# A change to a kernel

A Trainium2 kernel in Tile. Each change is traced through the code before it is run; then its result is given, and at the end why.

## The inputs

From the reference program:

~~~python
D_MODEL = 1024
BATCH = 1
SEQ = 1024
DEPTH = 1
DEC_BATCH = 8
DEC_SEQ = 8
PAST_LEN = 8192
PAGE_SIZE = 128
HEAD_DIM = 64
N_RET_HEADS = 8
RET_WIDTH = N_RET_HEADS * HEAD_DIM
N_SWA_HEADS = 8
N_SWA_KV = 2
SWA_GROUP = N_SWA_HEADS // N_SWA_KV
SWA_WIDTH = N_SWA_HEADS * HEAD_DIM
SWA_KV_WIDTH = N_SWA_KV * HEAD_DIM
MIX_WIDTH = RET_WIDTH + SWA_WIDTH
IN_WIDTH = 4 * RET_WIDTH + SWA_WIDTH + 2 * SWA_KV_WIDTH
D_FF = 4 * D_MODEL
WINDOW = 128
RET_CHUNK = 128
EPS = 1e-6
NEG_INF = -1e30
kernel_name = "hymba_retention_swa_sink_decode_step"
_drawn_inputs = setup_inputs
def setup_inputs(seed: int = 0) -> dict:
    key = jax.random.key(seed)
    ks = jax.random.split(key, 14)
    wb = min(WINDOW, PAST_LEN)
    f32 = jnp.float32
    return {
        "x_prompt": jax.random.normal(ks[0], (BATCH, SEQ, D_MODEL), f32),
        "x_sample": jax.random.normal(ks[1], (DEC_BATCH, DEC_SEQ, D_MODEL), f32),
        "state_ret": 0.5 * jax.random.normal(ks[2], (DEC_BATCH, N_RET_HEADS, HEAD_DIM, HEAD_DIM), f32),
        "cache_swa_k": jax.random.normal(ks[3], (DEC_BATCH, wb, N_SWA_KV, HEAD_DIM), f32),
        "cache_swa_v": jax.random.normal(ks[4], (DEC_BATCH, wb, N_SWA_KV, HEAD_DIM), f32),
        "norm_mix_gain": 1.0 + 0.02 * jax.random.normal(ks[5], (D_MODEL,), f32),
        "w_in": jax.random.normal(ks[6], (D_MODEL, IN_WIDTH), f32) * D_MODEL ** -0.5,
        "q_norm_gain": 1.0 + 0.02 * jax.random.normal(ks[7], (HEAD_DIM,), f32),
        "k_norm_gain": 1.0 + 0.02 * jax.random.normal(ks[8], (HEAD_DIM,), f32),
        "attn_sinks": jax.random.normal(ks[9], (N_SWA_HEADS,), f32),
        "w_out": jax.random.normal(ks[10], (MIX_WIDTH, D_MODEL), f32) * MIX_WIDTH ** -0.5,
        "norm_ffn_gain": 1.0 + 0.02 * jax.random.normal(ks[11], (D_MODEL,), f32),
        "w_up": jax.random.normal(ks[12], (D_MODEL, D_FF), f32) * D_MODEL ** -0.5,
        "w_down": jax.random.normal(ks[13], (D_FF, D_MODEL), f32) * D_FF ** -0.5,
    }
def setup_inputs(seed=0):
    import zlib
    import numpy as np
    out = dict(_drawn_inputs(seed))
    spreads = {}
    factors = {'q_norm_gain': 8.0, 'k_norm_gain': 2.961, 'norm_ffn_gain': 3.255, 'attn_sinks': 8.0}
    for name, (base, spread) in spreads.items():
        noise = np.random.default_rng([zlib.crc32(name.encode()), seed]).standard_normal(out[name].shape)
        drawn = base * np.exp(spread * noise) if base else spread * noise
        out[name] = __import__('jax').numpy.asarray(drawn.astype(out[name].dtype))
    for name, factor in factors.items():
        out[name] = (out[name] * factor).astype(out[name].dtype)
    return out
~~~

## The kernel

This version passes the check below. Parts that the changes do not touch are left out, as marked.

~~~python
from contextlib import ExitStack
import numpy as np
import concourse.bass as bass
import concourse.tile as tile
from concourse import mybir
from concourse._compat import with_exitstack
F32 = mybir.dt.float32
F32R = mybir.dt.float32r
AF = mybir.ActivationFunctionType
ALU = mybir.AluOpType
AX = mybir.AxisListType
PSUM = bass.MemoryType.PSUM
DRAM = bass.MemoryType.DRAM
TC_KW = {"schedule_with_timeline_sim": True}
P = 128
WARM = 18
T = 1088
NB = 8
Q = 272
CH = ((0, 384), (384, 384), (768, 320))
EPS = 1e-6
def tok_tile(t):
    off = 960 if t == 8 else t * 128
    c = min(off // 384, 2)
    return off, c, off - CH[c][0]
@with_exitstack
def hymba_layer(ctx: ExitStack, tc: tile.TileContext, a: dict, o: dict):
    nc = tc.nc
    const = ctx.enter_context(tc.tile_pool(name="const", bufs=1))
    front = ExitStack()
    slots = front.enter_context(tc.tile_pool(name="slots", bufs=1))
    proj = ExitStack()
    hnp = proj.enter_context(tc.tile_pool(name="hn", bufs=1, side="right", reuse_waits="tile"))
    ring = proj.enter_context(tc.tile_pool(name="ring", bufs=2, side="right", reuse_waits="tile"))
    scratch = ctx.enter_context(tc.tile_pool(name="scratch", bufs=1, space=DRAM))
    def slot(i, dt, name):
        return slots.tile([P, 3072], dt, tag=f"s{i}", name=name)
    def slot3(i, dt, name, cw):
        return slot(i, dt, name)[:, : 8 * cw].rearrange("p (k n) -> p k n", k=8)
    def hn_tile(x, c, cw):
        t_ = hnp.tile([P, 8 * cw], F32R, tag=f"hn{x}{c}", name=f"hn{x}{c}")
        return t_.rearrange("p (k n) -> p k n", k=8)
    def cload(name):
        t_ = const.tile(list(a[name].shape), F32, name="c_" + name)
        nc.sync.dma_start(t_, a[name])
        return t_
    def wload(src, kk, name, lo_eng="p", parts=2, after=()):
        hi = ring.tile([P, 2048], F32R, tag="whi", name=name + "_hi")
        lo = ring.tile([P, 2048], F32R, tag="wlo", name=name + "_lo")
        n = 2048 // parts
        after = list(after)
        for h in range(2):
            raw = ring.tile([P, 1024], F32, tag="raw", name=f"{name}_raw{h}", bufs=3)
            for q in range(0, 1024, n):
                nc.sync.dma_start(raw[:, q : q + n], src[:, h * 1024 + q : h * 1024 + q + n])
                if after:
                    load_x(*after.pop(0))
            for q in range(0, 1024, n):
                h_, l_ = (v[:, h * 1024 + q : h * 1024 + q + n] for v in (hi, lo))
                r_ = raw[:, q : q + n]
                nc.scalar.copy(h_, r_)
                eng = nc.vector if lo_eng[(2 * h + q // n) % len(lo_eng)] == "v" else nc.gpsimd
                eng.tensor_tensor(l_, r_, h_.bitcast(F32), ALU.subtract)
        return hi.rearrange("p (k n) -> p k n", k=kk), lo.rearrange("p (k n) -> p k n", k=kk)
    ones = const.tile([P, 64], F32, name="ones")
    nc.vector.memset(ones, 1.0)
    warm = const.tile([P, 1], F32, name="warm")
    nc.scalar.activation(warm, ones[:, 0:1], AF.Silu)
    g_mix = cload("g_mix")
    xs = [slot3(6 + c, F32, f"x{c}", cw) for c, (c0, cw) in enumerate(CH)]
    def load_x(c, k, n):
        c0, cw = CH[c]
        nc.sync.dma_start(
            xs[c][:, k : k + n, :],
            a["xT"][:, 8 * c0 + k * cw : 8 * c0 + (k + n) * cw].rearrange("p (k n) -> p k n", k=n),
        )
# ... lines 77 to 86 left out
    mhalf = const.tile([P, 1], F32, name="mhalf")
    nc.vector.memset(mhalf, -0.5)
    nsinks = const.tile([P, 9], F32, name="nsinks")
    nc.vector.tensor_scalar_mul(nsinks, sinks, -1.0)
    qg8 = const.tile([P, 1], F32, name="qg8")
    nc.vector.tensor_scalar_mul(qg8, qkg[:, 0:1], 0.125)
    halves2 = const.tile([P, 2], F32, name="halves2")
    nc.gpsimd.memset(halves2, 0.0)
    for h in range(2):
        nc.gpsimd.memset(halves2[h * 64 : h * 64 + 64, h : h + 1], 1.0)
    attn = ExitStack()
    nt = attn.enter_context(tc.tile_pool(name="nt", bufs=3))
    qr_d = scratch.tile([P, 4, T], F32, name="qr_d")
    kr_d = scratch.tile([P, 4, T], F32, name="kr_d")
    r_d = scratch.tile([T], F32, name="r_d")
    g_d = scratch.tile([P, 4, T], F32, name="g_d")
    ms_hi_d = scratch.tile([P, 4, T], F32, name="ms_hi_d")
    ms_lo_d = scratch.tile([P, 4, T], F32, name="ms_lo_d")
    mr_hi_d = scratch.tile([P, 4, T], F32, name="mr_hi_d")
    mr_lo_d = scratch.tile([P, 4, T], F32, name="mr_lo_d")
    y_d = scratch.tile([P, 4, 4, 2, Q], F32, name="y_d")
    u_d = [scratch.tile([P, 2, 2, 7, Q], F32, name=f"u_d{g}") for g in range(8)]
    def rsqrt_inplace(ap, n):
        nc.gpsimd.tensor_tensor(ap, ap, mhalf.broadcast_to([P, n]), ALU.pow)
    def split_scaled(src, gain, hi, lo):
        nc.scalar.activation(hi, src, AF.Copy, scale=gain)
        nc.vector.scalar_tensor_tensor(lo, src, gain, hi.bitcast(F32), ALU.mult, ALU.subtract)
    def square_sum(acc, src, k, nm, pool=False):
        cw = src.shape[-1]
        if pool:
            sq = acc if k == 0 else sp.tile([P, 384], F32, tag="qkst", name=f"sq{nm}_{k}")[:, :cw]
            nc.gpsimd.tensor_tensor(sq, src, src, ALU.mult)
            if k:
                nc.gpsimd.tensor_tensor(acc, acc, sq, ALU.add)
            return
        if k == 0:
            nc.scalar.activation(acc, src, AF.Square)
        else:
            sq = nt.tile([P, 512], F32, tag="ntmp", name=f"sq{nm}_{k}")
            nc.scalar.activation(sq[:, :cw], src, AF.Square)
            nc.vector.tensor_tensor(acc, acc, sq[:, :cw], ALU.add)
    def col_sums(out, src, rhs):
        for q in range(0, 128, 32):
            nc.tensor.matmul(out[q : q + 32], src[:, q : q + 32], rhs, start=True, stop=True)
    def inv_rms(acc, offs, rst, nm):
        n = len(offs)
        ps = psB.tile([P, 512], F32, tag="t2", name="psr" + nm)
        for i, r in enumerate(offs):
            col_sums(ps[:, i : i + 1], acc[:, r : r + 128], ones[:, 0:1])
        nc.vector.tensor_scalar(rst, ps[:, :n], 1.0 / 1024.0, EPS, ALU.mult, ALU.add)
        rsqrt_inplace(rst, n)
    def spread(c, rst, rsb):
        c0, cw = CH[c]
        n = min(cw, 1024 - c0) // 128
        nc.sync.dma_start(r_d[c0 : c0 + n * 128].rearrange("(t p) -> p t", p=128), rst[:, :n])
        if c == 2:
            nc.sync.dma_start(r_d[1024:1088].rearrange("(p t) -> p t", t=1), rst[64:128, n : n + 1])
        nc.sync.dma_start(rsb, r_d[c0 : c0 + cw].unsqueeze(0).broadcast_to([P, cw]))
    OFFS = ((0, 128, 256), (0, 128, 256), (0, 128, 192))
    def mm3(ps, lh, ll, rh, rl, first, last, more=False):
        nc.tensor.matmul(ps, lh, rh, start=first, stop=False, skip_group_check=more)
        nc.tensor.matmul(ps, ll, rh, start=False, stop=False, skip_group_check=more)
        nc.tensor.matmul(ps, lh, rl, start=False, stop=last, skip_group_check=more)
    psA = front.enter_context(tc.tile_pool(name="psA", bufs=3, space=PSUM))
    psB = front.enter_context(tc.tile_pool(name="psB", bufs=2, space=PSUM))
    wps = psB.tile([P, 512], F32, tag="t3", name="wps", bufs=1)
    for _ in range(WARM):
# ... lines 154 to 156 left out
    def bank(name):
        pool, tag, n = banks[turn[0] % 8]
        turn[0] += 1
        return pool.tile([P, 512], F32, tag=tag, bufs=n, name=name)
    hn = []
    rst = const.tile([P, 9], F32, name="rst")
    rsb = nt.tile([P, T], F32, tag="rsb", name="rsb", bufs=1)
    for c, (c0, cw) in enumerate(CH):
        hi, lo = hn_tile("h", c, cw), hn_tile("l", c, cw)
        for k in range(8):
            split_scaled(xs[c][:, k, :], g_mix[:, k : k + 1], hi[:, k, :], lo[:, k, :])
        hn.append((hi, lo))
    def proj_tok(t, w, ps):
        _, c, r = tok_tile(t)
        hi, lo = hn[c]
        for k in range(8):
            lh, ll = hi[:, k, r : r + 128], lo[:, k, r : r + 128]
            mm3(ps[:, :256], lh, ll, w[0][:, k, :], w[1][:, k, :], k == 0, k == 7)
        return ps
    sp = attn.enter_context(tc.tile_pool(name="swa", bufs=2))
    def proj_feat(w, j, c, ps):
        cw = CH[c][1]
        for k in range(8):
            lh, ll = (w[i][:, k, j * 128 : j * 128 + 128] for i in range(2))
            mm3(ps[:, :cw], lh, ll, hn[c][0][:, k, :], hn[c][1][:, k, :], k == 0, k == 7)
        return ps
    for c, (c0, cw) in list(enumerate(CH))[:2]:
        for k in range(8):
            square_sum(rsb[:, c0 : c0 + cw], xs[c][:, k, :], k, f"m{c}", c < 2)
# ... lines 186 to 190 left out
    q8 = sp.tile([P, 8, 4, 8], F32, tag="q8", name="q8", bufs=1)
    nc.vector.memset(q8s, 0.0)
    slopes = sp.tile([P, 8], F32, tag="slopes", name="slopes", bufs=1)
    for h in range(8):
        nc.gpsimd.memset(slopes[:, h : h + 1], -(2.0 ** -(h + 1)))
    dtab = sp.tile([P, 256], F32, tag="dtab", name="dtab", bufs=1)
    nslope = sp.tile([P, 1], F32, tag="nslope", name="nslope", bufs=1)
    for d_, s_ in ((dtab, "dtab"), (nslope, "nslope")):
        nc.sync.dma_start(d_, a[s_])
    k8 = sp.tile([P, 192], F32, tag="k8", name="k8", bufs=1)
    v8 = sp.tile([64, 128], F32, tag="v8", name="v8", bufs=1)
    rq = sp.tile([P, 8, 2, 4], F32, tag="rq", name="rq", bufs=1)
    nsl = sp.tile([P, 8, 2, 4], F32, tag="nsl", name="nsl", bufs=1)
    def inv_rms_q(c):
        t_ = slice(3 * c, min(3 * c + 3, 8))
        n = t_.stop - t_.start
        rt8 = rst[:, t_].unsqueeze(2).broadcast_to([P, n, 8])
        rqf, nslf = (v[:, t_].rearrange("p t h j -> p t (h j)") for v in (rq, nsl))
        nc.vector.tensor_tensor(rqf, rqf, rt8, ALU.mult)
        nc.vector.tensor_tensor(rqf, rqf, rt8, ALU.mult)
        nc.vector.tensor_scalar(rqf, rqf, 1.0 / 64.0, EPS, ALU.mult, ALU.add)
        rsqrt_inplace(rq[:, t_].rearrange("p t h j -> p (t h j)"), 8 * n)
        nc.vector.tensor_tensor(rqf, rqf, rt8, ALU.mult)
        nc.vector.reciprocal(nslf, rqf)
        nc.vector.tensor_tensor(nslf, nslf, slopes.unsqueeze(1).broadcast_to([P, n, 8]), ALU.mult)
    def proj_q(blk, w):
        for c, (c0, cw) in enumerate(CH):
            for jj in range(2):
                j = 2 * blk + jj
                ps = proj_feat(w, jj, c, bank("psq"))
                sq = nt.tile([P, 512], F32, tag="ntmp", name="sqq")
# ... lines 222 to 235 left out
                pr = psB.tile([P, 512], F32, tag="t2", name="prq")
# ... lines 237 to 249 left out
    kl = sl8[:, 2048:3072]
    for c, (c0, cw) in enumerate(CH):
        acc = rsb[:, c0 : c0 + cw]
        inv_rms(acc, OFFS[c], rst[:, 3 * c : 3 * c + 3], f"m{c}")
    for c, (c0, cw) in enumerate(CH):
        spread(c, rst[:, 3 * c : 3 * c + 3], rsb[:, c0 : c0 + cw])
    w = wload(a["w_in"][2], 8, "wkv", "v")
    for t in range(9):
        off, c, r0 = tok_tile(t)
        rt = rst[:, t : t + 1]
        ps = proj_tok(t, w, psA.tile([P, 512], F32, tag="mm", name="pst"))
        sq = sp.tile([P, 128], F32, tag="hsq", name="hsq")
        nc.scalar.activation(sq, ps[:, :128], AF.Square, scale=rt)
        r = sp.tile([P, 2], F32, tag="hr", name="hr")
        nc.vector.tensor_reduce(r, sq.rearrange("p (h d) -> p h d", h=2), AX.X, ALU.add)
        nc.vector.tensor_scalar(r, r, 1.0 / 64.0, EPS, ALU.mult, ALU.add)
        rsqrt_inplace(r, 2)
        nc.vector.tensor_scalar(r, r, rt, None, ALU.mult)
        kn = sp.tile([P, 128], F32, tag="kn", name="kn")
        nc.vector.tensor_tensor(
# ... lines 270 to 272 left out
        pt = psB.tile([P, 512], F32, tag="t2", name="ptk")[:, :128]
        nc.tensor.transpose(pt, kn, ident)
        if t < 8:
            cols = slice(t * 128, t * 128 + 128)
            for kv in range(2):
# ... lines 278 to 282 left out
                )
            nc.vector.tensor_scalar(vs[:, t, :], ps[:, 128:256], rt, None, ALU.mult)
        if t == 7:
            nc.vector.tensor_scalar(k8[:, 0:128], pt, qkg[:, 1:2], None, ALU.mult)
        if t == 8:
            nc.vector.tensor_scalar(k8[:, 128:192], pt[:, 64:128], qkg[:, 1:2], None, ALU.mult)
            nc.vector.tensor_scalar(v8, ps[64:128, 128:256], rt[64:128], None, ALU.mult)
    proj_q(1, wload(a["w_in"][1], 8, "wq1", "v"))
    for c_ in range(8):
# ... lines 292 to 295 left out
    pr = psB.tile([P, 512], F32, tag="t2", name="prq8")
# ... lines 297 to 299 left out
    rq8 = sp.tile([P, 8], F32, tag="rq8", name="rq8", bufs=1)
    nsl8 = sp.tile([P, 4], F32, tag="nsl8", name="nsl8", bufs=1)
# ... lines 302 to 314 left out
    def softmax(s, n, sk, nsk, nm, scale=None):
        mx = sp.tile([P, 4], F32, tag="mx", name="mx" + nm)
        nc.vector.tensor_reduce(mx, s, AX.X, ALU.max, negate=True)
        if scale is not None:
            nc.vector.tensor_tensor(mx, mx, scale, ALU.mult)
        nc.vector.tensor_tensor(mx, mx, nsk, ALU.min)
        es = sp.tile([P, 4], F32, tag="es", name="es" + nm)
        nc.vector.tensor_tensor(es, sk, mx, ALU.add)
        ss = sp.tile([P, 4], F32, tag="ss", name="ss" + nm)
# ... lines 324 to 330 left out
        nc.vector.reciprocal(ss, ss)
        nc.gpsimd.tensor_tensor(s, s, ss.unsqueeze(2).broadcast_to([P, 4, n]), ALU.mult)
    def transposed(s, j0, n, nm):
        pp = psB.tile([P, 512], F32, tag="t2", name="pp" + nm)
        for g in range(4):
            nc.tensor.transpose(pp[:n, g * 128 : g * 128 + 128], s[:, g, j0 : j0 + n], ident)
        return pp
    def mix_store(mh, ml, t0, n):
        for d_, m_ in ((ms_hi_d, mh), (ms_lo_d, ml)):
            nc.sync.dma_start(d_[:, :, t0 : t0 + n], m_[:, : 4 * n].bitcast(F32).rearrange("p (g n) -> p g n", g=4))
    def swa_block(c):
        pts = []
        mh = sp.tile([P, 512], F32R, tag="mh", name=f"mh{c}")
        ml = sp.tile([P, 512], F32R, tag="ml", name=f"ml{c}")
        k0 = max(c - 1, 0) * 128
        n = 128 if c == 0 else 256
        for kv in range(2):
# ... lines 348 to 350 left out
            qx = sp.tile([P, 4, 128], F32R, tag="qx", name="qx" + nm)
# ... lines 352 to 354 left out
            st = sp.tile([P, 4, 256], F32, tag="s", name="s" + nm)
            s = st[:, :, 256 - n :]
            for gg in range(2):
                ps = psB.tile([P, 512], F32, tag="t1", name="sc" + nm)
# ... lines 359 to 367 left out
            pt = sp.tile([P, 2, 512], F32, tag="pt", name="pt" + nm)
            for h in halves:
# ... lines 370 to 372 left out
                else:
                    nc.vector.tensor_copy(pt[:, h, :], pp)
            pts.append(pt)
        po = psB.tile([P, 512], F32, tag="t3", bufs=1, name=f"po{c}")
        for h in halves:
# ... lines 378 to 395 left out
    s8 = sp.tile([P, 4, 256], F32, tag="s", name="s8")[:, :, :192]
    for tt in range(2):
        ps = psB.tile([P, 512], F32, tag="t1", name="sc8")
# ... lines 399 to 417 left out
    for h, n in ((0, 128), (1, 64)):
        pp = transposed(s8, h * 128, n, "s")
        pt = nt.tile([P, 512], F32, tag="ntmp", name=f"pt8{h}")
        nc.vector.tensor_copy(pt[:n], pp[:n])
        ptv.append(pt.rearrange("p (t b k r) -> p t b k r", t=4, b=2, k=2))
    po8 = psB.tile([P, 512], F32, tag="t3", bufs=1, name="po8")
    rows = [slice(kv * 64, kv * 64 + 64) for kv in range(2)]
    for kv, p_ in enumerate(rows):
        nc.tensor.matmul(po8[p_, :256], v8[:, p_], ptv[1][0:64, :, :, kv, :], start=True, stop=False)
    for b in range(8):
        for kv, p_ in enumerate(rows):
            nc.tensor.matmul(
                po8[p_, b * 32 : b * 32 + 32], vc[:, b, p_], ptv[0][:, b // 2, b % 2, kv, :], start=False, stop=b == 7
            )
    mh = sp.tile([P, 512], F32R, tag="mh", name="mhs")
    ml = sp.tile([P, 512], F32R, tag="ml", name="mls")
# ... lines 434 to 438 left out
    for blk in range(4):
        w = wload(a["w_in"][3 + blk], 8, f"wqk{blk}")
        dst = qr_d if blk < 2 else kr_d
        for j in range(2):
            m = (blk % 2) * 2 + j
            for c, (c0, cw) in enumerate(CH):
                ps = proj_feat(w, j, c, psA.tile([P, 512], F32, tag="mm", name="psf"))
                st = sp.tile([P, 384], F32, tag="qkst", name="qkst")
                nc.vector.tensor_tensor(st[:, :cw], ps[:, :cw], rsb[:, c0 : c0 + cw], ALU.mult)
                nc.sync.dma_start(dst[:, m, c0 : c0 + cw], st[:, :cw])
    for blk in range(2):
        w = wload(a["w_in"][7 + blk], 8, f"wg{blk}")
        for j in range(2):
            for c, (c0, cw) in enumerate(CH):
                ps = proj_feat(w, j, c, psA.tile([P, 512], F32, tag="mm", name="psg"))
                st = sp.tile([P, 384], F32, tag="qkst", name="gst")[:, :cw]
                nc.vector.tensor_tensor(st, ps[:, :cw], rsb[:, c0 : c0 + cw], ALU.mult)
                nc.scalar.activation(st, st, AF.Silu)
                nc.sync.dma_start(g_d[:, 2 * blk + j, c0 : c0 + cw], st)
    attn.close()
    ret = ExitStack()
    rp = ret.enter_context(tc.tile_pool(name="ret", bufs=2, reuse_waits="tile"))
    def ret_load(t):
        off = tok_tile(t)[0]
        qt, kt = (
            rp.tile([P, 4, 128], F32, tag=n + "8" * (t == 8), name=f"{n}{t}", bufs=1 + (t < 8)) for n in ("qt", "kt")
        )
        nc.sync.dma_start(qt, qr_d[:, :, off : off + 128])
        nc.sync.dma_start(kt, kr_d[:, :, off : off + 128])
        gt = rp.tile([P, 4, 128], F32, tag="gt", name=f"gt{t}", bufs=4)
        nc.sync.dma_start(gt, g_d[:, :, off : off + 128])
        return qt, kt, gt
    loaded8 = ret_load(8)
    w_v = [wload(a["w_in"][9 + i], 8, f"wv{i}") for i in range(2)]
    decs = rp.tile([P, 48], F32, tag="decs", name="decs", bufs=1)
# ... lines 474 to 479 left out
    mixtok8 = rp.tile([P, 512], F32, tag="mixtok8", name="mixtok8", bufs=1)
    state = None
    states = [rp.tile([P, 4, 2, 64], F32, tag=f"state{i}", name=f"state{i}", bufs=1) for i in range(2)]
    for st_ in states:
        nc.gpsimd.memset(st_, 0.0)
    intra = rp.tile([P, 8, 128], F32, tag="intra", name="intra", bufs=1)
    qdec = rp.tile([P, 4, 128], F32, tag="qdec", name="qdec", bufs=1)
# ... lines 487 to 495 left out
    nc.sync.dma_start(qdecS, a["qdecS"])
    nc.gpsimd.memset(sl7b[:, 1280:2304], 0.0)
    nc.vector.tensor_tensor(ident2, ident[:, 0:64], ident[:, 64:128], ALU.add)
    vts = {}
    def value_block(t):
        vt = vts[t] = rp.tile([P, 512], F32, tag="vt", name=f"vtr{t}", bufs=5)
        for i in range(2):
            ps = proj_tok(t, w_v[i], psA.tile([P, 512], F32, tag="mm", name="pst"))
            nc.scalar.activation(vt[:, i * 256 : i * 256 + 256], ps[:, :256], AF.Copy, scale=rst[:, t : t + 1])
    def retention_block(t):
        nonlocal state
        off, _, _ = tok_tile(t)
# ... lines 508 to 511 left out
        if t == 8:
            for hh in range(2):
                ps = psB.tile([P, 512], F32, tag="t1", name="rs" + nm)
# ... lines 515 to 520 left out
                pt = rp.tile([P, 4, 128], F32, tag="rpt", name="rpt" + nm, bufs=3)
# ... lines 522 to 527 left out
        else:
            nc.scalar.copy(kh, kt)
            nc.gpsimd.tensor_tensor(kl, kt, kh.bitcast(F32), ALU.subtract)
            for hh in range(2):
                q_ = slice(hh * 64, hh * 64 + 64)
                nc.scalar.copy(qbh[q_, :, hh, :], qt[q_])
                nc.vector.tensor_tensor(qbl[q_, :, hh, :], qt[q_], qbh[q_, :, hh, :].bitcast(F32), ALU.subtract)
            for i in range(2):
                ps = psB.tile([P, 512], F32, tag="t1", name="rs" + nm)
                for p_ in (2 * i, 2 * i + 1):
                    cc = (p_ % 2) * 256
                    mm3(ps[:, cc : cc + 256], kh[:, p_, :], kl[:, p_, :], qbh[:, p_, :, :], qbl[:, p_, :, :], True, True)
                pt = rp.tile([P, 4, 128], F32, tag="rpt", name="rpt" + nm, bufs=3)
                nc.vector.tensor_tensor(
# ... lines 542 to 544 left out
        pk = psB.tile([P, 512], F32, tag="t2", name="pk" + nm)
        for p_ in range(4):
            nc.tensor.transpose(pk[:, p_ * 128 : p_ * 128 + 128], kt[:, p_, :], ident)
        kd = rp.tile([P, 512], F32, tag="kd", name="kd" + nm, bufs=1)
# ... lines 549 to 555 left out
        po = psB.tile([P, 512], F32, tag="t3", bufs=1, name="ro" + nm)
        for h in range(8):
            for q_ in (slice(64, 128),) if t == 8 else (slice(0, 64), slice(64, 128)):
                nc.tensor.matmul(
                    po[q_, h * 64 : h * 64 + 64], pts[h][rr, q_], vt[rr, h * 64 : h * 64 + 64],
                    start=h == 0, stop=h == 7 and t == 0,
                )
        if t == 8:
            for hh in range(2):
                r_ = slice(hh * 64, hh * 64 + 64)
                nc.gpsimd.tensor_tensor(
                    qdm[r_, :, :, hh, :], qt[r_, :, 64:128].rearrange("p q (b n) -> p q b n", b=4),
                    qdecS[r_].rearrange("p q (b n) -> p q b n", b=4), ALU.mult,
                )
            pc = psB.tile([P, 512], F32, tag="t2", name="pc" + nm)
# ... lines 571 to 585 left out
            for p_ in range(4):
                pu = psB.tile([P, 512], F32, tag="t2", name="pu" + nm)
                for hh in range(2):
                    h = 2 * p_ + hh
                    vx = sl8b[:, 2048 + hh * 512 : 2560 + hh * 512]
                    nc.gpsimd.tensor_tensor(
                        vx[64:128].rearrange("p (b e) -> p b e", b=8),
                        vt[64:128, h * 64 : h * 64 + 64].unsqueeze(1).broadcast_to([64, 8, 64]),
# ... lines 594 to 602 left out
        else:
            if cross:
                qd = rp.tile([P, 4, 128], F32, tag="qd", name="qd" + nm, bufs=1)
                nc.gpsimd.tensor_tensor(qd, qt, qdec, ALU.mult)
                for p_ in range(4):
                    nc.tensor.matmul(
# ... lines 609 to 611 left out
            pu = psB.tile([P, 512], F32, tag="t2", name="pu" + nm)
# ... lines 613 to 634 left out
        sq = rp.tile([P, 512], F32, tag="osq", name="osq" + nm, bufs=1)
        nc.scalar.activation(sq[rr], po[rr], AF.Square)
        r = rp.tile([P, 8], F32, tag="orr", name="orr" + nm)
        nc.vector.tensor_reduce(r[rr], sq[rr].rearrange("p (h d) -> p h d", h=8), AX.X, ALU.add)
        nc.vector.tensor_scalar(r[rr], r[rr], 1.0 / 64.0, EPS, ALU.mult, ALU.add)
        nc.gpsimd.tensor_tensor(r[rr], r[rr], mhalf[rr].broadcast_to([nr, 8]), ALU.pow)
        mt = mixtok8 if t == 8 else rp.tile([P, 512], F32, tag="mt", name="mt" + nm)
        nc.vector.tensor_tensor(
            mt[rr].rearrange("p (h d) -> p h d", h=8), po[rr].rearrange("p (h d) -> p h d", h=8),
            r[rr].unsqueeze(2).broadcast_to([nr, 8, 64]), ALU.mult,
        )
        return mt, gt
    def mix_block(t, mt, gt):
        off, c, r0 = tok_tile(t)
        d0 = 64 if t == 8 else 0
        pm = psB.tile([P, 512], F32, tag="t2", name="pm")
# ... lines 651 to 658 left out
        nc.scalar.copy(hi, g_)
        nc.gpsimd.tensor_tensor(lo, g_, hi.bitcast(F32), ALU.subtract)
        for d_, m_ in ((mr_hi_d, hi), (mr_lo_d, lo)):
            nc.sync.dma_start(d_[:, :, off + d0 : off + 128], m_.bitcast(F32))
    mixb = slot(6, F32R, "mixb").rearrange("p (t i k n) -> p t i k n", t=3, i=2, k=4)
    def pool(name, bufs=1, side=None, space=None):
        kw = {"space": space} if space else {}
        return tc.tile_pool(name=name, bufs=bufs, side=side, reuse_waits="tile", **kw)
    def halve(hi, lo, src, lo_eng):
        nc.scalar.copy(hi, src)
        lo_eng.tensor_tensor(lo, src, hi.bitcast(F32), ALU.subtract)
    def wsplit(src, tag, name, lo_eng):
        w = (mid if tag == "wb" else mw).tile([P, 2, 512], F32R, tag=tag, name=name, bufs=4)
        halve(w[:, 0, :], w[:, 1, :], src, lo_eng)
        return w
    def rawload(src, name, tag="raw", pl=None):
        raw = (pl or mw).tile([P, 1024], F32, tag=tag, name=name, bufs=3)
        nc.sync.dma_start(raw, src)
        return raw
    mix, acc, fs = {}, {}, {}
    def mix_load(s, half, pl):
        for x, d_ in zip("hl", (ms_hi_d, ms_lo_d) if half == "a" else (mr_hi_d, mr_lo_d)):
            t_ = mix[s, half + x] = pl.tile([P, 4, 2, Q], F32R, tag=f"mix{half}{x}", name=f"mix{half}{x}{s}")
            nc.sync.dma_start(
                t_.bitcast(F32).rearrange("p k h n -> p k (h n)"), d_[:, :, 2 * Q * s : 2 * Q * s + 2 * Q]
            )
    def out_proj(s, m, psum):
        raw = rawload(a["w_out"][m], f"wo{s}_{m}_raw")
        w = [wsplit(raw[:, i * 512 : i * 512 + 512], "wa", f"wo{s}_{m}_{i}", nc.vector) for i in range(2)]
        y = om.tile([P, 2, Q], F32, tag="y", name=f"y{s}_{m}", bufs=2)
        nc.sync.dma_start(y.rearrange("p h n -> p (h n)"), a["xY"][:, s, m, :])
        for h in range(2):
            ps = psum()
            for k in (4, 5, 6, 7, 0, 1, 2, 3):
                lh, ll = (w[k // 4][:, i, k % 4 * 128 : k % 4 * 128 + 128] for i in range(2))
                mh, ml = (mix[s, ("r" if k < 4 else "a") + x][:, k % 4, h, :] for x in "hl")
                mm3(ps, lh, ll, mh, ml, k == 4, k == 3)
            nc.vector.tensor_tensor(y[:, h, :], ps, y[:, h, :], ALU.add)
        kk, k2 = m % 4, m // 4
        nc.sync.dma_start(y_d[:, 2 * k2 : 2 * k2 + 2, kk, s, :], y)
        if m > 5 and s == 0:
            f = mx0.tile([P, 2, Q], F32, tag=f"f{m}", name=f"f{s}_{m}")
        else:
            f = om.tile([P, 2, Q], F32, tag=f"f{min(m, 4)}", name=f"f{s}_{m}", bufs=1 + m // 4)
        fs[s, m] = f
        nc.vector.tensor_scalar(f, y, g_ffn[:, m : m + 1], None, ALU.mult)
        if m == 0:
            acc[s] = mw.tile([P, 2, Q], F32, tag="acc", name=f"acc{s}")
# ... lines 707 to 710 left out
    def operands(s, m):
        kk, k2 = m % 4, m // 4
        f = fs[s, m]
        def put(i, src):
            halve(ops[i][s][0][:, kk, :], ops[i][s][1][:, kk, :], src, nc.vector)
        if k2 == 0:
            put(B11, f[:, 0, :])
            nc.gpsimd.tensor_tensor(f[:, 0, :], f[:, 1, :], f[:, 0, :], ALU.subtract)
            put(T1, f[:, 0, :])
        else:
            put(B21, f[:, 0, :])
            put(B22, f[:, 1, :])
            b12, t1 = fs[s, kk][:, 1, :], fs[s, kk][:, 0, :]
            nc.gpsimd.tensor_tensor(t1, f[:, 1, :], t1, ALU.subtract)
            put(T2, t1)
            nc.gpsimd.tensor_tensor(f[:, 0, :], f[:, 0, :], t1, ALU.subtract)
            put(T4, f[:, 0, :])
            nc.gpsimd.tensor_tensor(f[:, 1, :], f[:, 1, :], b12, ALU.subtract)
            put(T3, f[:, 1, :])
    def norm(s):
        ps = psM.tile([P, 512], F32, tag="b", name=f"psr{s}")
        accf = acc[s].rearrange("p h n -> p (h n)")
        for i, r in enumerate((0, 128, 256, 384, 416)):
            col_sums(ps[:, i : i + 1], accf[:, r : r + 128], ones[:, 0:1])
        rf = (rst, nsinks)[s][:, 0:5]
        nc.vector.tensor_scalar(rf, ps[:, :5], 1.0 / 1024.0, EPS, ALU.mult, ALU.add)
        rsqrt_inplace(rf, 5)
        c0 = 2 * Q * s
        nc.sync.dma_start(r_d[c0 : c0 + 512].rearrange("(t p) -> p t", p=128), rf[:, :4])
        nc.sync.dma_start(r_d[c0 + 512 : c0 + 544].rearrange("(p t) -> p t", t=1), rf[96:128, 4:5])
        nc.sync.dma_start(
            rsf[:, s, :, :].rearrange("p h n -> p (h n)"), r_d[c0 : c0 + 544].unsqueeze(0).broadcast_to([P, 544])
        )
# ... lines 744 to 753 left out
    held = {}
    for t in range(5):
        if t < 5:
            value_block(t + 3)
        held[t] = retention_block(t)
        if t:
            mix_block(t - 1, *held[t - 1])
    proj.close()
    mw = ctx.enter_context(pool("mw", side="right"))
    rsf = mw.tile([P, 2, 2, Q], F32, tag="rsf", name="rsf")
    ox = ExitStack()
    om = ox.enter_context(pool("o", side="right"))
    mxA = ox.enter_context(pool("mxA", side="right"))
    mx0x = ExitStack()
    mx0 = mx0x.enter_context(pool("mx0", side="right"))
    mix_load(0, "a", mx0)
    mix_load(1, "a", mxA)
    mix_block(4, *held[4])
    mix_load(0, "r", mx0)
    early = lambda: psA.tile([P, 512], F32, tag="mm", name="pso")[:, :Q]
# ... lines 774 to 779 left out
    for m in (6, 7):
        out_proj(0, m, early)
    ret.close()
    front.close()
    PROD = (1, 2, 6, 5, 7, 4, 3)
    B11, B21, B22, T1, T2, T3, T4 = range(7)
    RIGHT = {1: B11, 2: B21, 3: B22, 4: T4, 5: T1, 6: T2, 7: T3}
    psM = ctx.enter_context(pool("psM", 8, space=PSUM))
    def bank(name):
        return psM.tile([P, 512], F32, tag="b", name=name)[:, :Q]
    opx = ExitStack()
    ops = [[None, None] for _ in range(7)]
    def operand_tiles(s):
        opp = opx.enter_context(pool(f"ops{s}", side="left"))
        for i in PROD:
            ops[RIGHT[i]][s] = [
                opp.tile([P, 4, Q], F32R, tag=f"op{i}{x}", name=f"op{RIGHT[i]}_{s}{x}") for x in "hl"
            ]
    late = lambda: bank("pso")
    operand_tiles(0)
    for m in range(8):
        operands(0, m)
    mx0x.close()
    operand_tiles(1)
    mix_load(1, "r", ox.enter_context(pool("mxR", side="right")))
    for m in range(8):
        out_proj(1, m, late)
        operands(1, m)
        if m == 1:
            norm(0)
    ox.close()
    mid = ctx.enter_context(pool("u", side="right"))
    def left(order, src, name, lo_eng, raw_tag="raw", raw_pool=None, s_tag="S", s_pool=None, tags=("wa", "wb")):
        r1 = rawload(src[:, :1024], f"{name}_r1", raw_tag, raw_pool)
        r2 = rawload(src[:, 1024:], f"{name}_r2", raw_tag, raw_pool)
        a11, a12, a21, a22 = r1[:, :512], r1[:, 512:], r2[:, :512], r2[:, 512:]
        have = {1: a11, 2: a12, 4: a22}
        def comb(i, p_, q_, op):
            t_ = have[i] = (s_pool or mid).tile([P, 512], F32, tag=s_tag, name=f"{name}_s{i}", bufs=4)
            nc.gpsimd.tensor_tensor(t_, p_, q_, op)
        for n, i in enumerate(order):
            if i in (5, 6) and 5 not in have:
                comb(5, a21, a22, ALU.add)
                comb(6, have[5], a11, ALU.subtract)
            if i == 7:
                comb(7, a11, a21, ALU.subtract)
            if i == 3:
                comb(3, a12, have[6], ALU.subtract)
            yield wsplit(have[i], tags[n % len(tags)], f"{name}_w{i}", lo_eng)
    def up(fp):
        gen = left(PROD, a["w_up"][fp], f"wu{fp}", nc.vector)
        x, y, z = ([bank(f"ps{n}{s}") for s in range(2)] for n in "xyz")
        home = {1: (x, True), 2: (y, True), 6: (x, False), 5: (z, True), 7: (x, False), 4: (x, False), 3: (z, False)}
        rt = [mid.tile([P, 7, Q], F32, tag="rt", name=f"rt{fp}_{s}", bufs=2) for s in range(2)]
        held, wait = {}, []
        def tq(n, s):
            return mid.tile([P, Q], F32, tag="tq", name=f"{n}{fp}_{s}", bufs=10)
        def add(n, s, bank_):
            t_ = held[n, s]
            nc.vector.tensor_tensor(t_, t_, bank_, ALU.add)
            return t_
        def act(t_, src, s, h, dst):
            nc.vector.scalar_tensor_tensor(t_, src, 0.0, rsf[:, s, h, :], ALU.max, ALU.mult)
            nc.scalar.activation(dst, t_, AF.Square)
        for i in PROD:
            w = next(gen)
            for s in range(2):
                bk, first = home[i][0][s], home[i][1]
                for k in range(4):
                    lh, ll = (w[:, j, k * 128 : k * 128 + 128] for j in range(2))
                    rh, rl = (ops[RIGHT[i]][s][j][:, k, :] for j in range(2))
                    mm3(bk, lh, ll, rh, rl, first and k == 0, k == 3, not first)
                if i in (1, 6, 7):
                    t_ = held[i, s] = tq(f"m{i}", s)
                    nc.scalar.copy(t_, bk)
                if i == 2:
                    t_ = add(1, s, bk)
                    wait.append((t_, t_, s, 0, rt[s][:, B11, :]))
                    if fp or s == 0:
                        act(*wait.pop())
                    else:
                        norm(1)
                if i == 7:
                    if wait:
                        act(*wait.pop())
                    t_ = add(7, s, z[s])
                    act(t_, t_, s, 1, rt[s][:, B22, :])
                if i == 4:
                    act(tq("v", s), bk, s, 0, rt[s][:, B21, :])
                    held["v", s] = None
                if i == 3:
                    t_ = add(6, s, bk)
                    r12 = mid.tile([P, Q], F32, tag="r12", name=f"r12{fp}_{s}", bufs=2)
                    act(t_, t_, s, 1, r12)
                    r = rt[s]
                    sub = lambda o_, p_, q_: nc.gpsimd.tensor_tensor(o_, p_, q_, ALU.subtract)
                    sub(r[:, T1, :], r12, r[:, B11, :])
                    sub(r[:, T2, :], r[:, B22, :], r[:, T1, :])
                    sub(r[:, T3, :], r[:, B22, :], r12)
                    sub(r[:, T4, :], r[:, B21, :], r[:, T2, :])
                    nc.sync.dma_start(u_d[fp // 2][:, fp % 2, s, :, :], r)
    for fp in range(16):
        up(fp)
    opx.close()
    dn = ctx.enter_context(pool("dn", side="left"))
    DOWN = (1, 6, 7, 4, 5, 3, 2)
    INTO = {1: 0, 6: 1, 7: 3, 4: 2, 5: 3, 3: 1, 2: 0}
    accs, done = {}, set()
    for g in range(8):
        gens = [
            left(DOWN, a["w_down"][2 * g + 1], f"wd{g}b", nc.gpsimd, "rawb", dn, "Sb", dn, ("wb",)),
            left(DOWN, a["w_down"][2 * g], f"wd{g}a", nc.gpsimd, tags=("wa",)),
        ]
        banks = {}
        for i in DOWN:
            ws = [next(gen) for gen in gens][::-1]
            ur = dn.tile([P, 2, 2, Q], F32, tag="ur", name=f"ur{g}_{i}", bufs=2)
            nc.sync.dma_start(ur, u_d[g][:, :, :, RIGHT[i], :])
            uu = [dn.tile([P, 2, 2, Q], F32R, tag=f"u{x}", name=f"u{x}{g}_{i}", bufs=2) for x in "hl"]
            if g == 0 and i == 1:
                for f in range(2):
                    halve(uu[0][:, f], uu[1][:, f], ur[:, f], nc.vector)
            else:
                halve(uu[0], uu[1], ur, nc.vector)
            q_ = INTO[i]
            if q_ not in accs:
                accs[q_] = dn.tile([P, 4, 2, Q], F32, tag=f"a{q_}", name=f"a{q_}")
            first = i in (1, 5, 2)
            for m in range(4):
                for s in range(2):
                    if first:
                        banks[m, s] = bank("psd")
                    ps = banks[m, s]
                    for f in range(2):
                        lh, ll = (ws[f][:, j, m * 128 : m * 128 + 128] for j in range(2))
                        mm3(ps, lh, ll, uu[0][:, f, s, :], uu[1][:, f, s, :], first and f == 0, f == 1, not first)
                    to = accs[q_][:, m, s, :]
                    if (q_, m, s) not in done:
                        done.add((q_, m, s))
                        nc.scalar.copy(to, ps)
                    else:
                        nc.vector.tensor_tensor(to, to, ps, ALU.add)
                if g == 7 and i in (5, 4, 3, 2):
                    nc.sync.dma_start(o["yT"][:, q_, m], accs[q_][:, m])
        for n in range(16):
            if n * 6 // 16 + 1 == g:
                yt = dn.tile([P, 2, Q], F32, tag="yt", name=f"yt{n}", bufs=2)
                nc.sync.dma_start(yt, y_d[:, n // 4, n % 4, :, :])
                to = accs[n // 4][:, n % 4]
                nc.vector.tensor_tensor(to, to, yt, ALU.add)
def _tables():
    f = np.float32
    lg = np.log(f(1.0) - f(2.0) ** (f(-5.0) - np.arange(8, dtype=f))).astype(f)
    i = np.arange(128, dtype=f)
    diff = i[None, :] - i[:, None]
    intra = np.where(diff >= 0, np.exp(lg[:, None, None] * np.maximum(diff, 0)), 0).astype(f) * f(0.125)
    intraP = np.ascontiguousarray(intra.transpose(1, 0, 2))
    intraS = np.zeros((128, 8, 128), f)
    for b in range(8):
        q = slice(64 + 8 * b, 72 + 8 * b)
# ... lines 940 to 943 left out
    qdecS = np.tile(qdecP[:, :, 0:8], (1, 1, 8))
    decs = np.zeros((128, 48), f)
    decs[:, 0:8] = np.exp(lg[None, :] * (f(127.0) - i[:, None])).astype(f) * f(0.125)
    decs[64:, 8:16] = np.tile(np.exp(lg[None, :] * (f(7.0) - i[:8, None])).astype(f) * f(0.125), (8, 1))
# ... lines 948 to 959 left out
    for b2 in range(2):
        for kv in range(2):
            for g in range(4):
                for ii in range(8):
# ... lines 964 to 966 left out
                    for t in range(4):
                        b = 2 * t + b2
                        stab[r, t, :128] = np.where(d < 128, d, big)
                        for jj in range(ii + 1):
                            stab[r, t, 128 + 8 * b + jj] = ii - jj
    return {
        "intraP": intraP, "intraS": intraS, "qdecP": qdecP, "qdecS": qdecS, "decs": decs,
        "dtab": dtab, "stab": stab, "nslope": nslope, "ident": np.eye(128, dtype=f),
    }
_OUTS = {
# ... lines 977 to 979 left out
def _layout(inp):
# ... lines 981 to 987 left out
    def quads(w):
        k, m = w.shape
        w = w.reshape(2, k // 256, 128, 2, m // 2).transpose(2, 3, 0, 1, 4)
        return w.reshape(128, 2 * k * m // 256)
    def kblocks(w, cols):
        return np.stack([w[:, cc].reshape(8, 128, 256).transpose(1, 0, 2).reshape(128, 2048) for cc in cols])
    r = np.arange
    qs_cols = 2048 + np.concatenate([np.concatenate([r(64) + j * 64, r(64) + (j + 4) * 64]) for j in range(4)])
# ... lines 996 to 1000 left out
    ar["w_up"] = np.stack([quads(f["w_up"][:, 256 * i : 256 * i + 256]) for i in range(16)])
    ar["w_down"] = np.stack([quads(f["w_down"][256 * i : 256 * i + 256]) for i in range(16)])
    ar["g_mix"] = f["norm_mix_gain"].reshape(8, 128).T
    ar["g_ffn"] = f["norm_ffn_gain"].reshape(8, 128).T
    ar["qkg"] = np.stack([np.tile(f["q_norm_gain"], 2), np.tile(f["k_norm_gain"], 2)], axis=1)
    sk = f["attn_sinks"]
    ar["sinks"] = np.concatenate([np.tile(sk[None], (128, 1)), np.tile(np.repeat(sk, 8), 2)[:, None]], axis=1)
    ar["kc"] = f["cache_swa_k"].reshape(8, 128, 128).transpose(2, 0, 1)
    ar["vc"] = f["cache_swa_v"].reshape(8, 128, 128).transpose(1, 0, 2)
    ar["s0"] = f["state_ret"].reshape(8, 4, 2, 64, 64).transpose(2, 3, 1, 0, 4).reshape(128, 4, 8, 64)
    return {k: np.ascontiguousarray(v) for k, v in ar.items()}
def _unlayout(r):
    y = r["yT"].reshape(128, 2, 2, 4, 2, Q).transpose(4, 2, 5, 1, 3, 0).reshape(T, 1024)
    st = r["st"].reshape(2, 64, 4, 64).transpose(2, 0, 1, 3).reshape(1, 8, 64, 64)
    kp = r["kp"].T.reshape(1, 128, 2, 64)
    vp = r["vp"].reshape(1, 128, 2, 64)
    s0 = r["s0"].reshape(2, 64, 4, 8, 64).transpose(3, 2, 0, 1, 4).reshape(8, 8, 64, 64)
    kc = r["kc"].transpose(1, 2, 0).reshape(8, 128, 2, 64)
    vc = np.concatenate([r["vc"].transpose(1, 0, 2), r["vc_new"].reshape(8, 8, 128)], axis=1).reshape(8, 128, 2, 64)
    outs = (y[:1024].reshape(1, 1024, 1024), y[1024:].reshape(8, 8, 1024), st, kp, vp, s0, kc, vc)
    return tuple(np.ascontiguousarray(v) for v in outs)
def kernel(**inputs):
    import concourse.bacc as _bacc
    from concourse.bass_utils import run_bass_kernel_spmd as _run
    arrays = _layout(inputs)
    nc = _bacc.Bacc("TRN2", target_bir_lowering=False, num_devices=1)
    a = {k: nc.dram_tensor("in_" + k, v.shape, F32, kind="ExternalInput").ap() for k, v in arrays.items()}
    o = {k: nc.dram_tensor("out_" + k, s, F32, kind="ExternalOutput").ap() for k, s in _OUTS.items()}
    with tile.TileContext(nc, **TC_KW) as tc:
        hymba_layer(tc, a, o)
    r = _run(nc, [{"in_" + k: v for k, v in arrays.items()}], core_ids=[0])
    return _unlayout({k: np.asarray(r.results[0]["out_" + k]) for k in _OUTS})
~~~

## The check

Each version is built for the chip and then run in the instruction-level simulator with its race detector on. The run must end, and the outputs must be finite and agree with the reference within bounds. A version can fail by a data race, a semaphore race, a deadlock, NaN or inf, wrong values, a read of memory that it has not written, or a refusal by the build. The simulator fills memory that was never written with NaN and refuses most reads of bytes that still belong to an earlier tile. Tile gives a tile its slot at its first write; tiles of one tag take their slots in the order in which the code first writes them, while other ready work may be reordered; a deadlock over slots is found when the kernel is built.

## Change 1, to the kernel above

~~~diff
--- before.py
+++ after.py
@@ -672,7 +672,7 @@
         halve(w[:, 0, :], w[:, 1, :], src, lo_eng)
         return w
     def rawload(src, name, tag="raw", pl=None):
-        raw = (pl or mw).tile([P, 1024], F32, tag=tag, name=name, bufs=3)
+        raw = (pl or mw).tile([P, 1024], F32, tag=tag, name=name, bufs=6 if tag == "rawb" else 3)
         nc.sync.dma_start(raw, src)
         return raw
     mix, acc, fs = {}, {}, {}
@@ -808,7 +808,9 @@
         if m == 1:
             norm(0)
     ox.close()
-    mid = ctx.enter_context(pool("u", side="right"))
+    mid = ctx.enter_context(pool("w", side="right"))
+    ux = ExitStack()
+    um = ux.enter_context(pool("u", side="right"))
     def left(order, src, name, lo_eng, raw_tag="raw", raw_pool=None, s_tag="S", s_pool=None, tags=("wa", "wb")):
         r1 = rawload(src[:, :1024], f"{name}_r1", raw_tag, raw_pool)
         r2 = rawload(src[:, 1024:], f"{name}_r2", raw_tag, raw_pool)
@@ -830,10 +832,10 @@
         gen = left(PROD, a["w_up"][fp], f"wu{fp}", nc.vector)
         x, y, z = ([bank(f"ps{n}{s}") for s in range(2)] for n in "xyz")
         home = {1: (x, True), 2: (y, True), 6: (x, False), 5: (z, True), 7: (x, False), 4: (x, False), 3: (z, False)}
-        rt = [mid.tile([P, 7, Q], F32, tag="rt", name=f"rt{fp}_{s}", bufs=2) for s in range(2)]
+        rt = [um.tile([P, 7, Q], F32, tag="rt", name=f"rt{fp}_{s}", bufs=2) for s in range(2)]
         held, wait = {}, []
         def tq(n, s):
-            return mid.tile([P, Q], F32, tag="tq", name=f"{n}{fp}_{s}", bufs=10)
+            return um.tile([P, Q], F32, tag="tq", name=f"{n}{fp}_{s}", bufs=10)
         def add(n, s, bank_):
             t_ = held[n, s]
             nc.vector.tensor_tensor(t_, t_, bank_, ALU.add)
@@ -869,7 +871,7 @@
                     held["v", s] = None
                 if i == 3:
                     t_ = add(6, s, bk)
-                    r12 = mid.tile([P, Q], F32, tag="r12", name=f"r12{fp}_{s}", bufs=2)
+                    r12 = um.tile([P, Q], F32, tag="r12", name=f"r12{fp}_{s}", bufs=2)
                     act(t_, t_, s, 1, r12)
                     r = rt[s]
                     sub = lambda o_, p_, q_: nc.gpsimd.tensor_tensor(o_, p_, q_, ALU.subtract)
@@ -881,26 +883,24 @@
     for fp in range(16):
         up(fp)
     opx.close()
+    ux.close()
     dn = ctx.enter_context(pool("dn", side="left"))
     DOWN = (1, 6, 7, 4, 5, 3, 2)
     INTO = {1: 0, 6: 1, 7: 3, 4: 2, 5: 3, 3: 1, 2: 0}
     accs, done = {}, set()
-    for g in range(8):
-        gens = [
-            left(DOWN, a["w_down"][2 * g + 1], f"wd{g}b", nc.gpsimd, "rawb", dn, "Sb", dn, ("wb",)),
-            left(DOWN, a["w_down"][2 * g], f"wd{g}a", nc.gpsimd, tags=("wa",)),
-        ]
+    for g, (f0, nf) in enumerate(((0, 2), (2, 4), (6, 4), (10, 4), (14, 2))):
+        gens = []
+        for f in range(nf):
+            own = ("rawb", dn, "Sb", dn) if f % 2 else ("raw", mw, "S", mid)
+            gens.append(left(DOWN, a["w_down"][f0 + f], f"wd{f0 + f}", nc.vector, *own, tags=("wb" if f % 2 else "wa",)))
         banks = {}
         for i in DOWN:
-            ws = [next(gen) for gen in gens][::-1]
-            ur = dn.tile([P, 2, 2, Q], F32, tag="ur", name=f"ur{g}_{i}", bufs=2)
-            nc.sync.dma_start(ur, u_d[g][:, :, :, RIGHT[i], :])
-            uu = [dn.tile([P, 2, 2, Q], F32R, tag=f"u{x}", name=f"u{x}{g}_{i}", bufs=2) for x in "hl"]
-            if g == 0 and i == 1:
-                for f in range(2):
-                    halve(uu[0][:, f], uu[1][:, f], ur[:, f], nc.vector)
-            else:
-                halve(uu[0], uu[1], ur, nc.vector)
+            ws = [next(gen) for gen in gens]
+            ur = dn.tile([P, 4, 2, Q], F32, tag="ur", name=f"ur{g}_{i}", bufs=2)
+            uu = [dn.tile([P, 4, 2, Q], F32R, tag=f"u{x}", name=f"u{x}{g}_{i}", bufs=2) for x in "hl"]
+            for f in range(0, nf, 2):
+                nc.sync.dma_start(ur[:, f : f + 2], u_d[(f0 + f) // 2][:, :, :, RIGHT[i], :])
+                halve(uu[0][:, f : f + 2], uu[1][:, f : f + 2], ur[:, f : f + 2], nc.vector)
             q_ = INTO[i]
             if q_ not in accs:
                 accs[q_] = dn.tile([P, 4, 2, Q], F32, tag=f"a{q_}", name=f"a{q_}")
@@ -910,19 +910,19 @@
                     if first:
                         banks[m, s] = bank("psd")
                     ps = banks[m, s]
-                    for f in range(2):
+                    for f in range(nf):
                         lh, ll = (ws[f][:, j, m * 128 : m * 128 + 128] for j in range(2))
-                        mm3(ps, lh, ll, uu[0][:, f, s, :], uu[1][:, f, s, :], first and f == 0, f == 1, not first)
+                        mm3(ps, lh, ll, uu[0][:, f, s, :], uu[1][:, f, s, :], first and f == 0, f == nf - 1, not first)
                     to = accs[q_][:, m, s, :]
                     if (q_, m, s) not in done:
                         done.add((q_, m, s))
                         nc.scalar.copy(to, ps)
                     else:
                         nc.vector.tensor_tensor(to, to, ps, ALU.add)
-                if g == 7 and i in (5, 4, 3, 2):
+                if g == 4 and i in (5, 4, 3, 2):
                     nc.sync.dma_start(o["yT"][:, q_, m], accs[q_][:, m])
-        for n in range(16):
-            if n * 6 // 16 + 1 == g:
+        if g in (1, 2):
+            for n in range(8 * g - 8, 8 * g):
                 yt = dn.tile([P, 2, Q], F32, tag="yt", name=f"yt{n}", bufs=2)
                 nc.sync.dma_start(yt, y_d[:, n // 4, n % 4, :, :])
                 to = accs[n // 4][:, n % 4]
~~~

### Trace

1. Hunks in order.
   - `rawload`: slot count becomes 6 for tag `rawb`; `raw` stays at 3.
   - Pools: `mid` is now pool "w", and a new pool `um` ("u", right side) sits under `ux`.
   - `up`: `rt`, `tq` and `r12` move from `mid` to `um`.
   - After `opx.close()`: `ux.close()` is added.
   - Down loop: 8 groups of 2 slices become 5 groups `(f0, nf)` = (0,2), (2,4), (6,4), (10,4), (14,2). There are `nf` generators: odd `f` uses `rawb`/`Sb`/`wb`, even `f` uses `raw`/`S`/`wa`. The low-half engine becomes `nc.vector`. `ur` and `uu` grow to `[P, 4, 2, Q]`, with one DMA and one halve per pair.
   - Matmul loop: `range(nf)`, stop at `nf - 1`.
   - Output: the store moves to `g == 4`; the `yt` adds happen at g 1 and 2.

2. Pools. `mid` opens, then `um`, both on the right; `um` closes first, so the stack order holds. `opx` is on the left. The later uses of `mid` are tag `S` and, through `wsplit`, tag `wb`, and `mid` stays open for both. `rt`, `tq` and `r12` are used only inside `up`, and all 16 calls precede `ux.close()`. Closed.

3. Space in the down phase, in bytes per partition.
   - `dn`: `rawb` 6*4096 = 24576; `Sb` 4*2048 = 8192; `ur`, `uh`, `ul` at 4*2*272*4 = 8704 each, times 2 slots, 52224 together; four `a{q_}` at 8704, 34816; `yt` 4352. Sum 124160.
   - `mid`: `S` 8192 and `wb` 16384, 24576.
   - `mw`, printed tags: `raw` 12288, `wa` 16384, `rsf` 4352, `acc` 2176, 35200.
   - The total is about 184 KB before `const`, against the roughly 208 KiB (212992 bytes) that the Trainium skill's SBUF page gives as usable on trn2. The margin is well above 5 KiB; small constants do not reach it.

4. Indices. `u_d[(f0 + f) // 2]` at f0=2, f=0,2 gives 1 and 2; at f0=14 gives 7. Each `u_d` has dims `[P, 2, 2, 7, Q]`, so `[:, :, :, RIGHT[i], :]` is `[P, 2, 2, Q]`, matching `ur[:, f : f + 2]`. `w_down` indices run 0..15, each once. `ws[f]` pairs with `uu[..][:, f]`: f0+f in `w_down` matches `fp // 2`, `fp % 2` in the store. The old reversal `[::-1]` is gone because the generators are now listed in ascending order. In groups with nf=2 only slots 0 and 1 are written and read. No unwritten bytes here.

5. Accumulation. `first and f == 0` sets start once per (m, s) bank, at i in (1, 5, 2), and `f == nf - 1` ends each chain. Eight banks are obtained from `psM` (8 slots) at i=1, again at 5, again at 2. Each bank's last reader (copy or add into `accs`) precedes the next request. No operand changes memory kind: the halves go from SBUF to SBUF on ScalarE and VectorE. Fine.

6. `yt` adds. After g=0 all four `accs` exist, since `INTO` covers 0..3. n runs 0..7 at g=1 and 8..15 at g=2: sixteen adds, all before the stores at g=4. Values would agree.

7. Tag `raw` with two generators. In group g=1, even f are 0 and 2: slices wd2 and wd4. Does `raw` hold enough slots? Each generator starts with
   `r1 = rawload(src[:, :1024], ...)` and `r2 = rawload(src[:, 1024:], ...)`.
   `ws = [next(gen) for gen in gens]` starts all four at i=1. On tag `raw` the first writes are wd2_r1, wd2_r2, wd4_r1, wd4_r2: four tiles over `bufs=3`.
   Lifetimes under `DOWN = (1, 6, 7, 4, 5, 3, 2)`:
   - r1 holds a11 and a12; a12 is read by `comb(3, a12, have[6], ...)` and by the wsplit of i=2, so r1 lives to the last item.
   - r2 holds a21 and a22; a22 is read by the wsplit of i=4, so r2 lives to the fourth item.
   The group-0 tiles of this tag can be released by the end of g=0, so the three slots go to wd2_r1, wd2_r2 and wd4_r1. wd4_r2 needs one of these back. The earliest candidate is wd2_r2, after the wsplit of wd2 at i=4.

8. Can reordering let wd2 run ahead to i=4? The wsplit tiles of even f share tag `wa`, 4 slots, first written in code order: wd2_w1, wd4_w1, wd2_w6, wd4_w6, wd2_w7, wd4_w7, wd2_w4. So wd2_w4 comes after wd4_w6. wd4_w6 reads `have[6]`, made by `comb(5, a21, a22, ALU.add)` then `comb(6, have[5], a11, ...)`, and a21 and a22 of wd4 lie in wd4_r2.
   Chain: wd4_r2 waits for a slot of `raw`; the slot frees only after wd2_w4; wd2_w4 follows wd4_w6 in its tag; wd4_w6 needs wd4_r2. wd4_r1 frees later still, at its own i=2. The cycle has no exit.

9. Does `rawb` escape? Six slots hold wd3 and wd5's four tiles, so it does. But the scratch tag `Sb`, like `S`, has `bufs=4` in `comb`. Per generator, s5 lives to the wsplit of i=5 and s6 to `comb(3, ...)`. At i=6 the two odd generators write wd3_s5, wd3_s6, wd5_s5, wd5_s6, which fills four slots. At i=7 wd3_s7 is the fifth, and needs one back. The earliest to free is wd3_s5, after wd3_w5, and wd3_w5 follows wd3_w7 in tag `wb`, which reads wd3_s7. That is a second cycle, independent of the first. With one generator per tag, as before, s5, s6, s7 and s3 fit four slots, and r1, r2 fit three.

10. Group g=0, nf=2, has one generator per tag: two `raw` tiles, four `S` tiles. It completes, so the trouble begins at g=1.

11. `wa` and `wb` themselves: two tiles per i over 4 slots, freed by the matmuls of that i. `ur`/`uu`: one per i over 2 slots. Neither closes a cycle.

12. Weighing. Space, indices, accumulation and output order hold on the printed lines. The slot shortage on `raw` (4 live tiles, 3 slots) and on `S`/`Sb` (a fifth live tile, 4 slots) is fixed by code order and tile lifetimes, on every schedule, and is met while the kernel is built. The left-out lines lie outside the deciding code. The expected outcome is a deadlock over slots in the second group.

Verdict before the run: it deadlocks (chance of passing: 3 in 100).

### Result

The version deadlocked.

~~~text
DeadlockException: Deadlock detected!
Tile yt2_11665 (needed by I-11666, InstDMACopy from kernel.py::927) is waiting for a slot of tag 'yt' of pool 'dn' (bufs=2); all of that tag's slots are held by yt0_11659, yt1_11662.
Tile wd3_s7_11007 (needed by I-11008, InstTensorTensor from kernel.py::821) is waiting for a slot of tag 'Sb' of pool 'dn' (bufs=4); all of that tag's slots are held by wd3_s5_10868, wd3_s6_10870, wd5_s5_10882, wd5_s6_10884.
Tile wd4_r2_10728 (needed by I-10729, InstDMACopy from kernel.py::676) is waiting for a slot of tag 'raw' of pool 'mw' (bufs=3); all of that tag's slots are held by wd2_r1_10712, wd2_r2_10714, wd4_r1_10726.
Tile wd9_r1_11704 (needed by I-11705, InstDMACopy from kernel.py::676) is waiting for a slot of tag 'rawb' of pool 'dn' (bufs=6); all of that tag's slots are held by wd3_r1_10719, wd3_r2_10721, wd5_r1_10733, wd5_r2_10735, wd7_r1_11690, wd7_r2_11692.
Tile uh1_4_11148 (needed by I-11151, InstTensorCopy from kernel.py::668) is waiting for a slot of tag 'uh' of pool 'dn' (bufs=2); all of that tag's slots are held by uh1_6_10890, uh1_7_11023.
Tile ur1_3_11413 (needed by I-11416, InstDMACopy from kernel.py::902) is waiting for a slot of tag 'ur' of pool 'dn' (bufs=2); all of that tag's slots are held by ur1_4_11147, ur1_5_11272.
If the tiles on a line above must be live at the same time, raise bufs= for their tag or give some of them another tag.
  line 1029, in kernel: with tile.TileContext(nc, **TC_KW) as tc:
~~~

## Trying a fix

Steps 7 to 9 found this: wd4_r2 waits on the three `raw` slots, wd3_s7 on the four `Sb` slots. The `f % 2` choice of `own` doubles generators per tag. `S` repeats the slip. Capacity belongs in `dn`, because `mw` and `mid` also share the crowded up phase.

~~~diff
--- before.py
+++ after.py
@@ -818,5 +818,5 @@
         have = {1: a11, 2: a12, 4: a22}
         def comb(i, p_, q_, op):
-            t_ = have[i] = (s_pool or mid).tile([P, 512], F32, tag=s_tag, name=f"{name}_s{i}", bufs=4)
+            t_ = have[i] = (s_pool or mid).tile([P, 512], F32, tag=s_tag, name=f"{name}_s{i}", bufs=9 if s_tag == "Sb" else 4)
             nc.gpsimd.tensor_tensor(t_, p_, q_, op)
         for n, i in enumerate(order):
@@ -892,5 +892,5 @@
         gens = []
         for f in range(nf):
-            own = ("rawb", dn, "Sb", dn) if f % 2 else ("raw", mw, "S", mid)
+            own = ("rawb", dn, "Sb", dn) if f else ("raw", mw, "S", mid)
             gens.append(left(DOWN, a["w_down"][f0 + f], f"wd{f0 + f}", nc.vector, *own, tags=("wb" if f % 2 else "wa",)))
         banks = {}
~~~

Only f=0 keeps `raw` and `S`: two tiles in three slots, three live in four. The other three generators need six `rawb` slots, all present, and three combinations each, nine `Sb` slots; each s3 follows a freed s7. `dn` grows by 10240 to 134400 bytes, about 194176 before constants, under 212992. The up phase does not grow. The `yt`, `uh` and `ur` waits should be consequences. Left-out allocations, or a fault hidden behind the build, remain the risk. Chance of passing: 88 in 100.

The patched version passed the check.

The run confirms that the build finds an order with six `rawb` and nine `Sb` slots, and that the `yt`, `uh` and `ur` waits went with the cycles; it was not on a chip. The patch cures the fault and keeps the groups of four slices, for 10240 more bytes in `dn`. Nine counts all three s7 tiles live together; fewer slots may do (not run). Neither hunk was tested alone.

## Why change 1 failed

The deciding rule comes from the check text: tiles of one tag are first written in code order, and each needs a free slot. A tag therefore locks when every slot's release lies behind a tile that itself waits for one of those slots. Before the change each of these tags served one generator, so two raw tiles fitted three slots, and the scratch tiles fitted four.

On a chip. The build stops while the instructions are being ordered, so no program exists and nothing reaches a chip.

The trace in hindsight. Steps 7 and 8 decided it, and step 9 named the second cycle, on `Sb`; the steps hold. The sums in step 3 recount to 124160, 24576 and 35200. The result settles the doubt whether wd2 could run ahead: it could not. Step 11 rightly treats `uh` and `ur` as no cause, though they appear among the waiting tags; the patched version leaves their slot counts alone and passes. Steps 7 to 9 rest on printed lines alone; step 3 counts printed tags only and takes the constants, some of them made in left-out lines, to be small.

To carry over. When a loop starts more generators that share a tile tag, count the tiles that each generator keeps live across its yields, multiply by the generators on that tag, add the tiles that the next item needs, and compare with `bufs`. On `Sb` the kept tiles alone, two for each of two generators, just fill the four slots, and wd3_s7 is the one too many. Then check whether every slot's release lies behind the tile that waits for it, directly or through the order of another tag.
